# Early separate load of one weight block for the first gate step of the FFN, with its combinations reordered

A Trainium2 kernel in raw Bass, reviewed for correctness before it was run.

## The reference

~~~python
import jax, jax.numpy as jnp
from jax import lax
import numpy as np
D_MODEL = 2048
BATCH = 1
SEQ = 512
DEPTH = 1
DEC_BATCH = 1
DEC_SEQ = 32
PAST_LEN = 256
CHUNK = 64
N_META = 16
MIX_WIDTH = D_MODEL
HEAD_DIM = 128
ATTN_WIDTH = MIX_WIDTH // 2
CONV_WIDTH = MIX_WIDTH - ATTN_WIDTH
N_HEADS = ATTN_WIDTH // HEAD_DIM
CONV_GROUP = 128
CONV_K = 3
D_FF = ((8 * D_MODEL // 3 + 255) // 256) * 256
IN_WIDTH = 3 * ATTN_WIDTH + 3 * CONV_WIDTH
SPLITS = [ATTN_WIDTH, 2 * ATTN_WIDTH, 3 * ATTN_WIDTH, 3 * ATTN_WIDTH + CONV_WIDTH, 3 * ATTN_WIDTH + 2 * CONV_WIDTH]
Q_BLOCK = 128
EPS = 1e-6
SB_SCALE = HEAD_DIM ** -0.5
kernel_name = "hymba_stickbreak_shortconv_stream_step"
def rms_norm(x, g):
    xf = x.astype(jnp.float32)
    y = xf * lax.rsqrt(jnp.mean(xf * xf, axis=-1, keepdims=True) + EPS)
    return (y * g.astype(jnp.float32)).astype(x.dtype)
def group_rms_norm(x, g, group):
    shp = x.shape
    n_grp = shp[-1] // group
    y = rms_norm(x.reshape(shp[:-1] + (n_grp, group)), g.reshape(n_grp, group))
    return y.reshape(shp)
def sb_attend(q, k, v, q_pos, k_pos):
    z = jnp.einsum('bqhd,bkhd->bhqk', q, k).astype(jnp.float32) * SB_SCALE
    visible = (k_pos[None, :] < q_pos[:, None])[None, None]
    log_1m_beta = jnp.where(visible, jax.nn.log_sigmoid(-z), 0.0)
    after = lax.cumsum(log_1m_beta, axis=3, reverse=True) - log_1m_beta
    w = jnp.where(visible, jnp.exp(jax.nn.log_sigmoid(z) + after), 0.0)
    return jnp.einsum('bhqk,bkhd->bqhd', w.astype(v.dtype), v)
def sb_attention_prompt(q, k, v):
    b, n, h, dh = q.shape
    n_blk = -(-n // Q_BLOCK)
    pad = n_blk * Q_BLOCK - n
    padw = ((0, 0), (0, pad), (0, 0), (0, 0))
    qp, kp, vp = jnp.pad(q, padw), jnp.pad(k, padw), jnp.pad(v, padw)
    pos = jnp.arange(n_blk * Q_BLOCK)
    q_blocks = qp.reshape(b, n_blk, Q_BLOCK, h, dh).transpose(1, 0, 2, 3, 4)
    pos_blocks = pos.reshape(n_blk, Q_BLOCK)
    out = lax.map(lambda a: sb_attend(a[0], kp, vp, a[1], pos), (q_blocks, pos_blocks))
    return out.transpose(1, 0, 2, 3, 4).reshape(b, n_blk * Q_BLOCK, h, dh)[:, :n]
def sb_attention_cached(q, k, v, k_cache, v_cache):
    p, t = k_cache.shape[1], q.shape[1]
    keys = jnp.concatenate([k_cache.astype(k.dtype), k], axis=1)
    vals = jnp.concatenate([v_cache.astype(v.dtype), v], axis=1)
    return sb_attend(q, keys, vals, p + jnp.arange(t), jnp.arange(p + t))
def short_conv(u, state, w):
    t = u.shape[1]
    ext = jnp.concatenate([state.astype(u.dtype), u], axis=1)
    y = sum(ext[:, i:i + t] * w[i].astype(u.dtype) for i in range(CONV_K))
    return y, ext[:, -(CONV_K - 1):]
def layer(h, attend, conv_state, w_in, w_out, conv_w, g_pre_mix, g_post_mix, g_attn_out,
          g_conv_out, g_pre_ffn, g_post_ffn, w_gate, w_up, w_down):
    b, t, _ = h.shape
    xn = rms_norm(h, g_pre_mix)
    proj = jnp.einsum('btd,de->bte', xn, w_in)
    q, k, v, gate_b, gate_c, conv_in = jnp.split(proj, SPLITS, axis=-1)
    q = q.reshape(b, t, N_HEADS, HEAD_DIM)
    k = k.reshape(b, t, N_HEADS, HEAD_DIM)
    v = v.reshape(b, t, N_HEADS, HEAD_DIM)
    attn = attend(q, k, v).reshape(b, t, ATTN_WIDTH)
    conv_y, conv_last = short_conv(gate_c * conv_in, conv_state, conv_w)
    mix = jnp.concatenate([group_rms_norm(attn, g_attn_out, HEAD_DIM),
                           group_rms_norm(gate_b * conv_y, g_conv_out, CONV_GROUP)], axis=-1)
    h = h + rms_norm(jnp.einsum('bte,ed->btd', mix, w_out), g_post_mix)
    xf = rms_norm(h, g_pre_ffn)
    ff = jax.nn.silu(jnp.einsum('btd,df->btf', xf, w_gate)) * jnp.einsum('btd,df->btf', xf, w_up)
    h = h + rms_norm(jnp.einsum('btf,fd->btd', ff, w_down), g_post_ffn)
    return h, k, v, conv_last
def setup_inputs(seed: int = 0) -> dict:
    key = jax.random.key(seed)
    ks = jax.random.split(key, 20)
    f32 = jnp.float32
    def nrm(k, shape, scale):
        return jax.random.normal(k, shape, f32) * scale
    def gain(k, shape):
        return 1.0 + 0.05 * jax.random.normal(k, shape, f32)
    return {
        "x_prompt": nrm(ks[0], (BATCH, SEQ, D_MODEL), 1.0),
        "x_sample": nrm(ks[1], (DEC_BATCH, DEC_SEQ, D_MODEL), 1.0),
        "cache_k": nrm(ks[2], (DEPTH, DEC_BATCH, PAST_LEN, N_HEADS, HEAD_DIM), 1.0),
        "cache_v": nrm(ks[3], (DEPTH, DEC_BATCH, PAST_LEN, N_HEADS, HEAD_DIM), 1.0),
        "state_conv": nrm(ks[4], (DEPTH, DEC_BATCH, CONV_K - 1, CONV_WIDTH), 1.0),
        "meta": nrm(ks[5], (N_META, D_MODEL), 1.0),
        "w_in": nrm(ks[6], (DEPTH, D_MODEL, IN_WIDTH), D_MODEL ** -0.5),
        "w_out": nrm(ks[7], (DEPTH, MIX_WIDTH, D_MODEL), MIX_WIDTH ** -0.5),
        "conv_w": nrm(ks[8], (DEPTH, CONV_K, CONV_WIDTH), CONV_K ** -0.5),
        "g_pre_mix": gain(ks[9], (DEPTH, D_MODEL)),
        "g_post_mix": gain(ks[10], (DEPTH, D_MODEL)),
        "g_attn_out": gain(ks[11], (DEPTH, ATTN_WIDTH)),
        "g_conv_out": gain(ks[12], (DEPTH, CONV_WIDTH)),
        "g_pre_ffn": gain(ks[13], (DEPTH, D_MODEL)),
        "g_post_ffn": gain(ks[14], (DEPTH, D_MODEL)),
        "w_gate": nrm(ks[15], (DEPTH, D_MODEL, D_FF), D_MODEL ** -0.5),
        "w_up": nrm(ks[16], (DEPTH, D_MODEL, D_FF), D_MODEL ** -0.5),
        "w_down": nrm(ks[17], (DEPTH, D_FF, D_MODEL), D_FF ** -0.5),
    }
def reference(x_prompt, x_sample, cache_k, cache_v, state_conv, meta, w_in, w_out, conv_w,
              g_pre_mix, g_post_mix, g_attn_out, g_conv_out, g_pre_ffn, g_post_ffn,
              w_gate, w_up, w_down):
    b = x_prompt.shape[0]
    hp = jnp.concatenate([jnp.broadcast_to(meta.astype(x_prompt.dtype)[None], (b, N_META, D_MODEL)),
                          x_prompt], axis=1)
    hs = x_sample
    zero_conv = jnp.zeros((b, CONV_K - 1, CONV_WIDTH), hp.dtype)
    kp_l, vp_l, cp_l, ks_l, vs_l, cs_l = [], [], [], [], [], []
    for l in range(DEPTH):
        params = (w_in[l], w_out[l], conv_w[l], g_pre_mix[l], g_post_mix[l], g_attn_out[l],
                  g_conv_out[l], g_pre_ffn[l], g_post_ffn[l], w_gate[l], w_up[l], w_down[l])
        hp, kp, vp, cp = layer(hp, sb_attention_prompt, zero_conv, *params)
        kc, vc = cache_k[l], cache_v[l]
        hs, ks_, vs_, cs_ = layer(hs, lambda q, k, v: sb_attention_cached(q, k, v, kc, vc),
                                  state_conv[l], *params)
        kp_l.append(kp); vp_l.append(vp); cp_l.append(cp)
        ks_l.append(ks_); vs_l.append(vs_); cs_l.append(cs_)
    y_prompt = hp[:, N_META:]
    y_sample = hs
    new_k_prompt = jnp.stack(kp_l)
    new_v_prompt = jnp.stack(vp_l)
    new_conv_prompt = jnp.stack(cp_l)
    new_k_sample = jnp.stack(ks_l)
    new_v_sample = jnp.stack(vs_l)
    new_conv_sample = jnp.stack(cs_l)
    return (y_prompt, y_sample, new_k_prompt, new_v_prompt, new_conv_prompt,
            new_k_sample, new_v_sample, new_conv_sample)
_drawn_inputs = setup_inputs
def setup_inputs(seed=0):
    import zlib
    import numpy as np
    out = dict(_drawn_inputs(seed))
    spreads = {}
    factors = {}
    for name, (base, spread) in spreads.items():
        noise = np.random.default_rng([zlib.crc32(name.encode()), seed]).standard_normal(out[name].shape)
        drawn = base * np.exp(spread * noise) if base else spread * noise
        out[name] = __import__('jax').numpy.asarray(drawn.astype(out[name].dtype))
    for name, factor in factors.items():
        out[name] = (out[name] * factor).astype(out[name].dtype)
    return out
~~~

## The kernel before

This version passed the check below.

Parts that the change does not touch are left out, as marked.

~~~python
from contextlib import ExitStack
import concourse.bass as bass
from concourse import mybir
F32 = mybir.dt.float32
F32R = mybir.dt.float32r
ALU = mybir.AluOpType
ACT = mybir.ActivationFunctionType
P = 128
EPS = 1e-6
def build_layer(nc, x_prompt, x_sample, cache_k, cache_v, state_conv, meta, w_in, w_out, conv_w,
                g_pre_mix, g_post_mix, g_attn_out, g_conv_out, g_pre_ffn, g_post_ffn,
                w_gate, w_up, w_down,
                y_prompt, y_sample, new_k_prompt, new_v_prompt, new_conv_prompt,
                new_k_sample, new_v_sample, new_conv_sample, h_scratch):
    D = x_prompt.shape[2]
    SEQ = x_prompt.shape[1]
    NMETA = meta.shape[0]
    TP = NMETA + SEQ
    TS = x_sample.shape[1]
    T = TP + TS
    HALF = T // 2
    LATE = slice(NMETA, T)
    LHALF = (T - NMETA) // 2
    KC = D // P
    HEADS = cache_k.shape[3]
    GROUPS = conv_w.shape[2] // P
    PAST = cache_k.shape[2]
    DFF = w_gate.shape[2]
    TAIL = TP % P
    MAIN = TP - TAIL
    QB = MAIN // P
    SCALE = float(P) ** -0.5
    assert ((T - NMETA) % 4, QB, TAIL, TS, PAST, HEADS, GROUPS) == (0, 4, 16, 32, 2 * P, 8, 8)
    TK = 8
    LEAD = 3
    SLOTS = 4
    PAIR_T = 12
    FRONT = 4
    FRONT_T = 2 * FRONT
    IN_T = FRONT_T + PAIR_T * GROUPS // 2
    QKV_STEPS = 3 * HEADS // 2
    IN_STEPS = QKV_STEPS - FRONT // 2
    OUT_T = 4 * KC + 6
    CH_OUT = IN_T // 2
    T_OUT = IN_T
    T_FF = IN_T + OUT_T
    KH = KC // 2
    TH = (T - NMETA) // 2
    TL = 2 * TH
    FF = DFF // P
    STEPS = FF
    RING_T = 4
# ... lines 53 to 55 left out
    KBS = [4, 4, 4, 4, 3, 3]
    NQ = KC // 4
    DSTEPS = NQ * len(KBS)
    ALL = STEPS + DSTEPS
    XD = 12
    assert 2 * sum(KBS) == FF and KH == 8 and TL == T - NMETA and max(KBS) == 4
    BANK = 512
# ... lines 63 to 65 left out
    ZW = B3 + queries_of[3]
    BC = B1 + queries_of[1]
    BNN = BC + 2 * TS
    BTT = BNN + TS
# ... lines 70 to 72 left out
    C_STATE, C_CONVW = 0, 16
    C_PREMIX, C_POSTMIX = 40, 56
    C_ATTN, C_CONV = 72, 80
    C_PREFFN, C_POSTFFN = 88, 104
    NCOL = 120
    with ExitStack() as ctx:
        slab = ctx.enter_context(nc.sbuf_tensor("slab", [P, 212736 // 4], F32))
# ... lines 80 to 82 left out
        def sem(name):
            return ctx.enter_context(nc.semaphore(name))
# ... lines 85 to 90 left out
        RAW = 2 * TK * P
# ... lines 92 to 134 left out
        XS_AT = {A11: 0, A12: 2, A22: 1, S3: 3, S1: 4, S4: 5, S2: 6}
# ... lines 136 to 146 left out
        IN_S_AT = {S2: 173056, S3: 190976, S1: 137216, S4: 155136}
# ... lines 148 to 159 left out
        XD_AT = [0, 1, 4, 5, 2, 3, 6, 7, 8, 9, 10, 11]
        HID_OF = {A11: 1, A12: 2, S2: 5, S3: 0, S1: 4, A22: 3, S4: 6}
# ... lines 162 to 164 left out
        LASTC = KC - 4
# ... lines 166 to 172 left out
        ff_scr = [nc.dram_tensor(f"ff_{part}_scr", (P, 7, FF // 2, TH), F32, kind="Internal").ap()
                  for part in ("hi", "lo")]
        qkv_scr = nc.dram_tensor("qkv_scr", (P, QKV_STEPS, 2, T), F32, kind="Internal").ap()
# ... lines 176 to 179 left out
        H_NEAR = 12
# ... lines 181 to 187 left out
        XQ = 4
        XQ_N = D // XQ
        SQUARES = XQ * (QB + 1)
# ... lines 191 to 194 left out
        ps = ctx.enter_context(nc.psum_tensor("ps", [P, 8, 512], F32))
# ... lines 196 to 235 left out
        hi_ready = sem("hi_ready")
        lo_ready = sem("lo_ready")
        first_used = sem("first_used")
        chunk_done = sem("chunk_done")
# ... lines 240 to 295 left out
        panel_loaded = [sem(f"panel_loaded{j}") for j in range(3)]
        second_loaded = sem("second_loaded")
        in_loaded = panel_loaded + [second_loaded]
        t_made = sem("t_made")
        tile_hi = sem("tile_hi")
        tile_lo = sem("tile_lo")
# ... lines 302 to 341 left out
        UNITS = (QB + 1) * (KC // 4)
# ... lines 343 to 352 left out
        WIDER = 8
# ... lines 354 to 377 left out
        SUMS_STEP = (SQUARES + 2) // 3
# ... lines 379 to 404 left out
        MIX_ORDER = list(range(7)) + [8, 9, 10, 7] + list(range(11, KC))
# ... lines 406 to 409 left out
        def round_weights(phase, k):
            t = tile_no(phase, k)
            nc.scalar.wait_ge(*raw_loaded(phase, k))
            if FRONT_T <= t < FRONT_T + SLOTS:
                nc.scalar.wait_ge(in_done, last_in_slot(t % SLOTS) + 1)
            elif out_tile(phase, k) >= 4 * KC + SLOTS:
                nc.scalar.wait_ge(product_done, k - SLOTS + 1)
            elif not known(t) or t >= SLOTS:
                nc.scalar.wait_ge(*tile_used(phase, k - SLOTS))
            nc.scalar.copy(w_hi[:, k % SLOTS, :], raw_slot(phase, k)).then_inc(hi_ready, 1)
        def rest_of_weights(phase, k, engine=nc.vector):
            t = tile_no(phase, k)
            engine.wait_ge(hi_ready, t + 1)
            engine.tensor_tensor(w_lo[:, k % SLOTS, :], raw_slot(phase, k),
                                 w_hi[:, k % SLOTS, :].bitcast(F32), ALU.subtract).then_inc(lo_ready, 1)
        def multiply(slot, nk, width, col, x_hi, x_lo, x_at, out, ks, first, last):
            half = out.shape[2]
            token = T - 2 * half
            hi = w_hi[:, slot, :].rearrange("p (k n) -> p k n", k=nk)
            lo = w_lo[:, slot, :].rearrange("p (k n) -> p k n", k=nk)
            for k in ks:
                for w, x, begins, ends in ((hi, x_hi, first and k == 0, False), (hi, x_lo, False, False),
                                           (lo, x_hi, False, last and k == nk - 1)):
                    for h in range(2):
                        mm = nc.tensor.matmul(out[:, h, :], w[:, k, col:col + width],
                                              x[:, x_at + k, token + h * half:token + (h + 1) * half],
                                              start=begins, stop=ends)
            return mm
        w_in_v = w_in[0].rearrange("(k p) n -> p k n", p=P)
        w_out_v = w_out[0].rearrange("(k p) n -> p k n", p=P)
        gate_up = [w[0].rearrange("(k p) n -> p k n", p=P) for w in (w_gate, w_up)]
        w_down_v = w_down[0].rearrange("(j h p) n -> p h j n", h=2, p=P)
        LAST = STEPS - 1
        first_pair = [sum(KBS[:b]) for b in range(len(KBS) + 1)]
        PRE = 6
        EARLY_TILES = [(2, 0, 0), (2, 1, 0), (1, 0, 0), (1, 1, 0), (1, 0, 1), (1, 1, 1)]
        PLAIN = 2
        PLAIN_RING = 4
        HALF_DONE = PRE + PLAIN_RING
        PLAIN_DONE = HALF_DONE + 8
        def products_by(step, q):
            return 7 * step + q + 3
        def ring(step, q):
            return q + 2 if step == PLAIN else 7 * step + q - 12
        def step_of(i):
            return (PLAIN, i - 2) if i < 9 else divmod(i + 12, 7)
        assert products_by(PLAIN, T2) == PLAIN_DONE + 1 and ring(PLAIN, T2) == PLAIN_RING
        assert ring(PLAIN, B22) == 8 and ring(PLAIN + 1, B11) == 9
        def slot_left(i):
            return {0: HALF_DONE + 1, 1: HALF_DONE + 2, 2: HALF_DONE + 5, 3: HALF_DONE + 6}.get(i, i + 15)
        def tokens_of(t):
            return slice(NMETA + t * TH, NMETA + (t + 1) * TH)
        def panel_of(step, half):
            before = 16 * (FRONT_T // 4 + IN_STEPS)
            if step == 0:
                return ((panels[0], panel_loaded[0], before + 16) if half == 0
                        else (second_panel, second_loaded, before + 16))
            load = 2 * step + half
            slot = (4 - load) % 3
            return panels[slot], panel_loaded[slot], before + 16 * ((load - 4) // 3 + 1 + (slot == 0))
        def tile_shape(step):
            return (KH, P) if step < STEPS else (KBS[(step - STEPS) // NQ], 2 * P)
        def in_tile(flat, step):
            k, n = tile_shape(step)
            return flat[:, 0:k * n].rearrange("p (k n) -> p k n", n=n)
        def panel_view(step, half):
            k, n = tile_shape(step)
            flat = panel_of(step, half)[0][:, :, :].rearrange("p k n -> p (k n)")
            return flat[:, 0:2 * k * n].rearrange("p (k n) -> p k n", n=2 * n)
        def block_of_weights(step, half, n):
            width = tile_shape(step)[1]
            return panel_view(step, half)[:, :, n * width:(n + 1) * width]
        def t2_of(step):
            return in_tile(t2_raw[:, :, :].rearrange("p k n -> p (k n)"), step)
        def raw_tile(i):
            if i < PLAIN_RING:
                return block_of_weights(0, i % 4 // 2, i % 2)
            step, q = step_of(i)
            if q == T2:
                return t2_of(step)
            half, n = {B11: (0, 0), T1: (0, 0), T3: (0, 1), B21: (1, 0), T4: (1, 0), B22: (1, 1)}[q]
            return block_of_weights(step, half, n)
        def tile_of(tiles, i):
            return in_tile(tiles[:, i % RING_T, :], 0 if i < PLAIN_RING else step_of(i)[0])
        def step_bank(step, letter):
            if step == PLAIN:
                return ps[:, {"a": 2, "c": 3, "b": 7}[letter], 0:TH]
# ... lines 497 to 507 left out
        AW = HEADS * P
# ... lines 509 to 513 left out
        def _(sp):
# ... lines 515 to 524 left out
            def load(phase, k, src):
                t = tile_no(phase, k)
                o = out_tile(phase, k)
                if o == 4 * KC + 5:
                    sp.wait_ge(lo_ready, t - 3)
                    sp.wait_ge(ms_ready, 4)
                elif o >= WIDER + 4:
                    sp.wait_ge(lo_ready, t - 3)
                elif o >= WIDER + 2:
                    sp.wait_ge(norm_summed, HEADS + GROUPS)
                elif t < FRONT_T:
                    if t >= 4:
                        sp.wait_ge(lo_ready, t - 3)
                else:
                    sp.wait_ge(lo_ready, t - 1)
                dst = raw_slot(phase, k).rearrange("p (k n) -> p k n", k=src.shape[-2])
                sp.dma_start(dst, src).then_inc(raw_loaded(phase, k)[0], 16)
# ... lines 542 to 547 left out
            HEAD_COLS = (2 * AW, AW, 0)
# ... lines 549 to 553 left out
            def load_x_again(k):
# ... lines 555 to 558 left out
                if j == 0:
                    sp.dma_start(x_again[0:NMETA, :], meta[:, f]).then_inc(x_reloaded, 16)
                    sp.dma_start(x_again[NMETA:P, :], xp[0:P - NMETA, f]).then_inc(x_reloaded, 16)
                elif j < QB:
                    sp.dma_start(x_again[:, :], xp[j * P - NMETA:(j + 1) * P - NMETA, f]).then_inc(x_reloaded, 16)
                else:
                    sp.dma_start(x_again[0:TAIL, :], xp[SEQ - TAIL:SEQ, f]).then_inc(x_reloaded, 16)
                    sp.dma_start(x_again[TAIL:TAIL + TS, :], x_sample[0][:, f]).then_inc(x_reloaded, 16)
            def load_in_tile(j, b):
                if j:
                    sp.wait_ge(in_lo, 7 * (j - 1) + {IN_B11: T1, IN_B12: T3, IN_B21: T4, IN_B22: B22}[b] + 1)
                else:
                    sp.wait_ge(lo_ready, FRONT_T - 3 + b)
                s = j + FRONT // 2
                half, n = {IN_B11: (0, 0), IN_B12: (0, 1), IN_B21: (1, 0), IN_B22: (1, 1)}[b]
# ... lines 574 to 604 left out
                    load((4, q, T_OUT), k, w_out_v[:, TK * (k % 2):TK * (k % 2 + 1),
                                                   at_col + k // 2 * P:at_col + (k // 2 + 1) * P])
            for q in range(2):
                load_out(q)
            sp.wait_ge(mixed, HEADS + GROUPS)
            sp.wait_ge(conv_stored, 32)
            sp.wait_ge(k_stored, 48 * HEADS)
            sp.wait_ge(v_stored, 48 * HEADS)
            sp.wait_ge(h_stored, 16 * KC)
            for q in range(2, KC):
                load_out(q)
                if q < 6:
                    c0 = 4 * (q - 2)
                    sp.dma_start(resid[:, c0:c0 + 4, :], h_scr[:, c0:c0 + 4, :]).then_inc(h_loaded, 16)
            for k in range(PRE):
                step, half, n = EARLY_TILES[k]
                at_col = step // 2 * 2 * P + n * P
                load((4, KC, T_OUT), k, gate_up[step % 2][:, TK * half:TK * (half + 1), at_col:at_col + P])
            def load_panel(step, half):
                _, loaded, _ = panel_of(step, half)
                if step < STEPS:
                    src = gate_up[step % 2][:, KH * half:KH * (half + 1), step // 2 * 2 * P:(step // 2 + 1) * 2 * P]
                else:
                    b, m = (step - STEPS) // NQ, (step - STEPS) % NQ
                    src = w_down_v[:, half, first_pair[b]:first_pair[b + 1], 4 * P * m:4 * P * (m + 1)]
                sp.dma_start(panel_view(step, half), src).then_inc(loaded, 16)
            sp.wait_ge(lo_ready, T_FF - 2)
            load_panel(0, 0)
            load_panel(0, 1)
            def store_hidden(j):
                sp.wait_ge(hid_split, j + 1)
                for part, src in enumerate((hid_hi, hid_lo)):
                    sp.dma_start(ff_scr[part][:, :, j, :], src[:, :, :].bitcast(F32)).then_inc(hid_stored, 16)
            for step in range(PLAIN, ALL):
                if step == PLAIN:
                    sp.wait_ge(tile_lo, 2)
                elif step == PLAIN + 1:
                    sp.wait_ge(xs_lo, 9)
                else:
                    sp.wait_ge(tile_lo, ring(step - 2, B22) + 1)
                load_panel(step, 0)
                if step == PLAIN:
                    sp.wait_ge(xs_lo, 9)
                else:
                    sp.wait_ge(tile_lo, ring(step - 1, T1) + 1)
                load_panel(step, 1)
                if step == LAST + 3:
                    store_hidden(FF // 2 - 1)
                if step > 3 and step % 2 == 0 and step // 2 - 2 < FF // 2 - 1:
                    store_hidden(step // 2 - 2)
                if step == ALL - NQ + 1:
                    sp.wait_ge(product_done, products_by(ALL - NQ - 1, B22))
                    sp.dma_start(h2_back[:, :, :], h_scr[:, :, LATE]).then_inc(h2_back_loaded, 16)
            for u in range(UNITS):
                g, j = u // (QB + 1), u % (QB + 1)
                n, f = rows_of(j), slice(4 * P * g, 4 * P * (g + 1))
                sp.wait_ge(y_made, u + 1)
                out = y_prompt[0][j * P:(j + 1) * P, f] if j < QB else y_sample[0][:, f]
                sp.dma_start(out, y_tok[0:n, j, f]).then_inc(y_stored, 16)
            sp.wait_ge(y_stored, 16 * UNITS)
        @block.tensor
        def _(pe):
            acts = (act_hi, act_lo)
            halves_of_tile = (list(range(TK // 2)), list(range(TK // 2, TK)))
            def chunk(phase, k, no, points, late=False):
                if no == FRONT:
                    pe.wait_ge(in_added, in_adds(IN_STEPS - 1, B21))
                elif no == FRONT + 1:
                    pe.wait_ge(in_added, in_adds(IN_STEPS - 1, T4))
                    pe.wait_ge(in_copied, in_copies(IN_STEPS - 1, B22))
                elif no >= 2:
                    pe.wait_ge(chunk_copied, no - 1)
                out = (acc_late if late else acc)[(k // 2) % 2]
                for half in range(2):
                    pe.wait_ge(lo_ready, tile_no(phase, k + half) + 1)
                    for part in range(2):
                        mm = multiply((k + half) % SLOTS, TK, P, 0, *acts, TK * half, out,
                                      halves_of_tile[part], half == 0, half == 1)
                        if part == 0:
                            points[2 * half]()
                    mm.then_inc((first_used, chunk_done)[half], 1)
                    points[2 * half + 1]()
            def turn(out, src, n):
                return nc.tensor.transpose(out, src, ident[0:n, 0:n])
            pe.wait_ge(const_ready, 4)
            for c in range(KC + 3):
# ... lines 691 to 705 left out
                if c >= 3:
                    k = c - 3
                    if k % TK == 0:
                        pe.wait_ge(lo_ready, k // TK + 1)
                    pe.wait_ge(x_ready, k + 1)
                    mm = multiply(k // TK, TK, P, 0, act_hi, act_lo, k // TK * TK, acc[0], [k % TK],
# ... lines 712 to 907 left out
            for at in range(KC + lag):
                for e, n in ((0, at), (1, at - lag)):
# ... lines 910 to 912 left out
                    if c % TK == 0:
                        pe.wait_ge(lo_ready, T_OUT + 2 * e + c // TK + 1)
                    if e == 0:
                        pe.wait_ge(*mix_chunk(c))
# ... lines 917 to 919 left out
            for e in range(2, 2 * KC):
# ... lines 921 to 924 left out
                for half in range(2):
                    pe.wait_ge(lo_ready, T_OUT + 2 * e + half + 1)
                    out_part(e, half, list(range(TK)))
                if e == KC:
# ... lines 929 to 934 left out
            def pre_product(k):
                step, half, n = EARLY_TILES[k]
                out = plain_bank(1, 0, n) if step == 1 else step_bank(PLAIN, "ac"[half])
                pe.wait_ge(lo_ready, T_OUT + 4 * KC + k + 1)
                pe.wait_ge(xs_lo, 3 if half else 2)
                pe.wait_ge(out_copied, 2 * KC)
# ... lines 941 to 995 left out
            for step in range(PLAIN, STEPS):
                j = step // 2
                for q in range(7):
# ... lines 999 to 1004 left out
                    if step == PLAIN + 1 and q in (B11, B21):
                        pe.wait_ge(hid_made, 1)
                    elif q == B11:
                        pe.wait_ge(*((silu_made, 4 * j), (c12_up, j - 1))[step % 2])
                    elif q == B21:
                        pe.wait_ge(c11_made, step - 3)
                    if q == T2:
# ... lines 1012 to 1094 left out
        def _(act):
            A = nc.scalar.activation
# ... lines 1097 to 1199 left out
            def in_tile_high(i):
# ... lines 1201 to 1205 left out
                if q in (B11, B21):
                    act.wait_ge(*in_arrived(j, IN_B11 if q == B11 else IN_B21))
                elif q != B22:
                    act.wait_ge(in_t_made, 4 * j + {T1: 1, T2: 2, T3: 3, T4: 4}[q])
                nc.scalar.copy(w_hi[:, i % SLOTS, :], in_raw_tile(q)).then_inc(in_hi, 1)
# ... lines 1211 to 1345 left out
                A(h2_sq[t][:, 4 * g:4 * g + 4, :], h, ACT.Square).then_inc(h2_squared, 1)
                act.dma_start(h_scr[:, 4 * g:4 * g + 4, tokens_of(t)], h).then_inc(h2_stored, 16)
            act.wait_ge(mixed, end)
            for e in range(2 * KC):
                t, n, q = e // KC, e % KC, e // 2
                if n == KC - 1:
                    load_log_table(1)
                for half in range(2):
                    ahead = 2 * e + half + LEAD
                    if 2 * e + half >= 2 and e < 2 * KC - 1:
                        round_weights((4, ahead // 4, T_OUT), ahead % 4)
                if e in (3, 5, 7, 9):
                    mix_high_late((e - 3) // 2)
                act.wait_ge(chunk_done, CH_OUT + e + 1)
                if n >= 2:
                    act.wait_ge(sq_added, (KC - 1) * t + n - 1)
                A(squares[n % 2][:, t * TH:(t + 1) * TH], ps[:, n % 4, 0:TH], ACT.Square).then_inc(sq_made, 1)
                if e == KC:
                    make_rstd(1)
                if e in (KC + 4, KC + 6):
                    for g in range(2):
                        square_stream(0, e - KC - 4 + g)
                if e == KC + 9:
                    make_rstd(2)
                if e == KC + 11:
                    x_high(xs[A11], x_block(0, KH // 2, 0), x_normed, 2, n=KH // 2)
                if e == KC + 12:
                    x_high(xs[A11], x_block(KH // 2, KH // 2, 0), x_normed, 2, k=KH // 2, n=KH // 2)
                if e == KC + 13:
                    x_high(xs[A12], x_block(KH, KH, 0), x_normed, 4)
            for ahead in range(4 * KC + LEAD - 2, 4 * KC + SLOTS):
                round_weights((4, ahead // 4, T_OUT), ahead % 4)
            def tile_high(i):
                if i < PLAIN_RING:
                    act.wait_ge(*panel_of(0, i // 2)[1:])
                    act.wait_ge(h2_made, 5 + i // 2)
                else:
                    step, q = step_of(i)
                    act.wait_ge(product_done, slot_left(i - RING_T))
                    if q in (B11, B21):
                        act.wait_ge(*panel_of(step, q)[1:])
                    elif q != B22:
                        act.wait_ge(t_made, 4 * (step - PLAIN) + {T1: 1, T2: 2, T3: 3, T4: 4}[q])
                nc.scalar.copy(tile_of(t_hi, i), raw_tile(i)).then_inc(tile_hi, 1)
            make_rstd(3)
            for g in range(4):
                if g < PRE - SLOTS:
                    round_weights((4, KC, T_OUT), SLOTS + g)
                square_stream(1, g)
                for i in ((), (0, 1), (2,), (3,))[g]:
                    tile_high(i)
            load_log_table(2)
            make_rstd(4)
            for k in (0, KH // 2):
                act.wait_ge(x_normed, 5 + k // 4)
                x_high(xs_a21, x_block(k, KH // 2, 1), rstd_ready, 5, k=k, n=KH // 2)
            for k in (0, KH // 2):
                x_high(xs[A22], x_block(KH + k, KH // 2, 1), x_normed, 7 + k // 4, k=k, n=KH // 2)
            def silu(block, ready):
                act.wait_ge(*ready)
                A(block, block, ACT.Silu).then_inc(silu_made, 1)
            def finish_gate(step, j):
                silu(quarter(gate, 1, 0), (c21_made, step - 1))
                act.wait_ge(product_done, products_by(step, B22))
                A(quarter(gate, 0, 1), step_bank(step, "a"), ACT.Silu).then_inc(silu_made, 1)
            def copy_out(out, step, q, letter, made):
                act.wait_ge(product_done, q + 1 if step == PLAIN and q == B11 else products_by(step, q))
                if step % 2:
                    act.wait_ge(hid_made, step // 2)
                elif step > PLAIN:
                    act.wait_ge({B11: c11_made, T2: c21_made, T3: c22_made}[q], step - 3)
                A(out[step % 2][:, :], step_bank(step, letter), ACT.Copy).then_inc(made, 1)
            def round_hidden(j):
                act.wait_ge(hid_summed, 4 * (j + 1))
                if j:
                    act.wait_ge(hid_stored, 32 * j)
                nc.scalar.copy(hid_hi[:, :, :], hid[:, :, :]).then_inc(hid_rounded, 1)
            def load_hidden(i):
                b, q = i // 7, i % 7
                act.wait_ge(hid_stored, 32 * first_pair[b + 1])
                for part in range(2):
                    act.dma_start(xd[:, XD_AT[i % XD], part, 0:KBS[b], :].bitcast(F32),
                                  ff_scr[part][:, HID_OF[q], first_pair[b]:first_pair[b + 1], :])\
                        .then_inc(xd_loaded[i % XD], 16)
            def load_hidden_after(step, q):
                first = []
                if step == LAST:
                    first = {0: (0, 1), 1: (2, 3), 3: (6,), 6: (4, 5)}.get(q, ())
                elif step == STEPS + 2 and 0 <= q < 5:
                    first = (7 + q,)
                for i in first:
# ... lines 1437 to 1449 left out
            act.wait_ge(tile_lo, PLAIN_RING)
            act.wait_ge(lo_ready, T_FF)
            x_high(xs[S2], x_block(0, KH, 0), s_made, 3)
            act.wait_ge(product_done, HALF_DONE + 4)
# ... lines 1454 to 1535 left out
        def _(dve):
            V = nc.vector
# ... lines 1538 to 1655 left out
            def in_combine(j, q):
                b11, b12, b21, b22 = (in_raw[:, b, :] for b in (IN_B11, IN_B12, IN_B21, IN_B22))
                t2 = in_t2[:, :]
                if q == T1:
                    dve.wait_ge(*in_arrived(j, IN_B11))
# ... lines 1661 to 1664 left out
                if q == T4:
                    dve.wait_ge(in_t_made, 4 * j + 2)
                out, x, y = {T1: (b11, b12, b11), T2: (t2, b22, b11), T3: (b12, b22, b12), T4: (b21, b21, t2)}[q]
                V.tensor_tensor(out, x, y, ALU.subtract).then_inc(in_t_made, 1)
            def in_s_rest(x, n):
# ... lines 1670 to 1842 left out
                    mix_rest_late((e - 4) // 2)
                dve.wait_ge(sq_made, e + 1)
                V.tensor_scalar(wide_c[:, n, tokens_of(t)], ps[:, n % 4, 0:TH], column(n + C_POSTMIX), None, ALU.mult)\
                    .then_inc(out_copied, 1)
                if e in (KC + 1, KC + 2):
                    for g in range(2):
                        scale_mix(0, 2 * (e - KC - 1) + g)
                if e in (KC + 3, KC + 5):
                    for g in range(2):
                        add_mix(0, e - KC - 3 + g)
                if e == KC + 7:
                    fold_squares(0)
                if e == KC + 8:
                    for level in range(1, 4):
                        fold_squares(level)
                if e == KC + 10:
                    dve.wait_ge(rstd_ready, 3)
                    dve.wait_ge(h2_stored, 16 * 4)
                    normalize(0, 0, 4)
                    normalize(0, 4, 4)
                if e == KC + 11:
                    normalize(0, 8, 4)
                    normalize(0, 12, 4)
                if e == KC + 12:
                    x_rest(xs[A11], 1, x_block(0, 0, 0, KH // 2), n=KH // 2)
                if e == KC + 13:
                    x_rest(xs[A11], 2, x_block(0, 0, KH // 2, KH // 2), k=KH // 2, n=KH // 2)
                if e == KC + 14:
                    x_rest(xs[A12], 3, x_block(KH, 0))
            for ahead in range(4 * KC + LEAD - 2, 4 * KC + SLOTS):
                rest_of_weights((4, ahead // 4, T_OUT), ahead % 4)
            def tile_rest(i):
                dve.wait_ge(tile_hi, i + 1)
                V.tensor_tensor(tile_of(t_lo, i), raw_tile(i), tile_of(t_hi, i).bitcast(F32), ALU.subtract)\
                    .then_inc(tile_lo, 1)
            def combine(step, q):
                b11, b12 = (block_of_weights(step, 0, n) for n in range(2))
                b21, b22 = (block_of_weights(step, 1, n) for n in range(2))
                t2 = t2_of(step)
                if q == T1 and step == PLAIN:
                    dve.wait_ge(*panel_of(step, 0)[1:])
                if q == T2:
                    dve.wait_ge(*panel_of(step, 1)[1:])
                    dve.wait_ge(t_made, 4 * (step - PLAIN) + 1)
                if q == T4:
                    dve.wait_ge(t_made, 4 * (step - PLAIN) + 2)
                out, x, y = {T1: (b11, b12, b11), T2: (t2, b22, b11), T3: (b12, b22, b12), T4: (b21, b21, t2)}[q]
                V.tensor_tensor(out, x, y, ALU.subtract).then_inc(t_made, 1)
            a11, a21 = (x_block(0, t) for t in range(2))
            a12, a22 = (x_block(KH, t) for t in range(2))
            for g in range(-1, 4):
                if g + 1 < 4:
                    scale_mix(1, g + 1)
                if g >= 0:
                    add_mix(1, g)
                    if g < PRE - SLOTS:
                        rest_of_weights((4, KC, T_OUT), SLOTS + g)
            dve.wait_ge(h2_made, 8)
            for i in range(PLAIN_RING):
                tile_rest(i)
            dve.wait_ge(rstd_ready, 5)
            dve.wait_ge(h2_stored, 16 * 8)
            for c in (0, 4, 8):
                normalize(1, c, 4)
            for k in (0, KH // 2):
                x_rest(xs_a21, 4 + k // 4, x_block(0, 1, k, KH // 2), k=k, n=KH // 2)
            normalize(1, 12, 4)
            for k in (0, KH // 2):
                x_rest(xs[A22], 6 + k // 4, x_block(KH, 1, k, KH // 2), k=k, n=KH // 2)
            dve.wait_ge(xs_lo, 7)
            V.tensor_tensor(a22, a21, a22, ALU.add).then_inc(s_made, 1)
            dve.wait_ge(s_made, 1)
            V.tensor_tensor(a21, a11, a21, ALU.subtract).then_inc(s_made, 1)
            dve.wait_ge(s_made, 2)
            V.tensor_tensor(a11, a22, a11, ALU.subtract).then_inc(s_made, 1)
            dve.wait_ge(s_made, 3)
            V.tensor_tensor(a12, a12, a11, ALU.subtract).then_inc(s_made, 1)
            x_rest(xs[S2], 8, a11)
            combine(PLAIN, T1)
            x_rest(xs[S3], 9, a21)
            combine(PLAIN, T2)
            combine(PLAIN, T3)
            tile_rest(ring(PLAIN, T2))
            def sum_of(step, up, t, n):
                return up[1][:, :] if step % 2 else quarter(gate, t, n)
            def c11(step):
                dve.wait_ge(product_done, B21 + 1 if step == PLAIN else products_by(step, B21))
                dve.wait_ge(m1_copied, step - 1)
                if step >= 2 and step % 2 == 0:
                    dve.wait_ge(hid_made, step // 2)
                V.tensor_tensor(sum_of(step, m1, 0, 0), step_bank(step, "c"), m1[step % 2][:, :], ALU.add)\
                    .then_inc(c11_made, 1)
            def c22(step):
                dve.wait_ge(product_done, products_by(step, T1))
                dve.wait_ge(m7_copied, step - 1)
                V.tensor_tensor(sum_of(step, m7, 1, 1), step_bank(step, "a"), m7[step % 2][:, :], ALU.add)\
                    .then_inc(c22_made, 1)
            def c21(step):
                dve.wait_ge(product_done, products_by(step, T4))
                dve.wait_ge(u2_copied, step - 1)
                V.tensor_tensor(sum_of(step, u2, 1, 0), step_bank(step, "b"), u2[step % 2][:, :], ALU.add)\
                    .then_inc(c21_made, 1)
            def times_gate(step):
                dve.wait_ge(product_done, products_by(step, B22))
                dve.wait_ge(silu_made, 4 * (step // 2 + 1))
                if 1 < step < LAST:
                    dve.wait_ge(hid_stored, 32 * (step // 2))
                out = quarter(gate if step == LAST else hid, 0, 1)
                V.tensor_tensor(out, step_bank(step, "a"), quarter(gate, 0, 1), ALU.mult).then_inc(c12_up, 1)
            def times_gate_rest(step):
                dve.wait_ge(c21_made, step - 1)
                if step == LAST:
                    dve.wait_ge(hid_stored, 32 * (step // 2))
                    dve.wait_ge(c12_up, FF // 2 - 1)
                    V.tensor_copy(quarter(hid, 0, 1), quarter(gate, 0, 1))
                V.tensor_tensor(quarter(hid, 0, 0), m1[1][:, :], quarter(gate, 0, 0), ALU.mult)
                V.tensor_tensor(quarter(hid, 1, 1), m7[1][:, :], quarter(gate, 1, 1), ALU.mult)
                V.tensor_tensor(quarter(hid, 1, 0), u2[1][:, :], quarter(gate, 1, 0), ALU.mult).then_inc(hid_made, 1)
            d21, d11, d12, d22, s1, s2, s4 = (hid[:, h, :] for h in range(7))
            def hidden_sums(j):
                dve.wait_ge(hid_made, j + 1)
                V.tensor_tensor(s1, d21, d22, ALU.add).then_inc(hid_summed, 1)
                dve.wait_ge(hid_summed, 4 * j + 1)
                V.tensor_tensor(d21, d11, d21, ALU.subtract).then_inc(hid_summed, 1)
# ... lines 1967 to 1981 left out
            for step in range(PLAIN, STEPS):
                after_up = step % 2 == 0 and step > PLAIN
                tile_rest(ring(step, T3))
                if step == PLAIN:
                    x_rest(xs[S1], 10, a22)
                combine(step, T4)
                if after_up:
                    times_gate(step - 1)
# ... lines 1990 to 2005 left out
                tile_rest(ring(step + 1, B11))
                combine(step + 1, T1)
                c22(step)
                combine(step + 1, T2)
                tile_rest(ring(step + 1, B21))
                c21(step)
                combine(step + 1, T3)
                tile_rest(ring(step + 1, T2))
            def take_down(d, q):
# ... lines 2015 to 2021 left out
                if before is not None:
                    dve.wait_ge(y_added, 7 * d + before + 1)
                elif d >= NQ:
                    dve.wait_ge(y_added, 7 * (d - NQ) + 7)
                if before is None and d < NQ:
# ... lines 2027 to 2029 left out
            for d in range(DSTEPS):
# ... lines 2031 to 2037 left out
                tile_rest(ring(step, T3))
                combine(step, T4)
                if d == 0:
                    times_gate(LAST)
# ... lines 2042 to 2055 left out
                if more:
                    tile_rest(ring(step + 1, B11))
                    combine(step + 1, T1)
                take_down(d, T1)
                if more:
                    combine(step + 1, T2)
                    tile_rest(ring(step + 1, B21))
                take_down(d, T4)
                if more:
                    combine(step + 1, T3)
                    tile_rest(ring(step + 1, T2))
            take_down(DSTEPS - 1, B22)
# ... lines 2068 to 2090 left out
        def _(pool):
            G = nc.gpsimd
# ... lines 2093 to 2127 left out
_INS = ["x_prompt", "x_sample", "cache_k", "cache_v", "state_conv", "meta", "w_in", "w_out", "conv_w",
        "g_pre_mix", "g_post_mix", "g_attn_out", "g_conv_out", "g_pre_ffn", "g_post_ffn",
        "w_gate", "w_up", "w_down"]
def kernel(**inputs):
# ... lines 2132 to 2137 left out
    args = [nc.dram_tensor(n, a.shape, _mybir.dt.from_np(a.dtype), kind="ExternalInput").ap()
# ... lines 2139 to 2146 left out
    for i, shape in enumerate(outs):
        args.append(nc.dram_tensor(f"out_{i}_dram", shape, _mybir.dt.float32, kind="ExternalOutput").ap())
    args.append(nc.dram_tensor("h_scratch", (128, d // 128, tp + ts), _mybir.dt.float32, kind="Internal").ap())
# ... lines 2150 to 2153 left out
~~~

## The change

In the FFN's first seven-product gate step (`PLAIN`), T2 and T3 need block b22, but the second weight panel is loaded only after `xs_lo` reaches 9. The change loads b22 of that step directly into the `t2` buffer as soon as the raw-weight slot is free, signalled on `second_loaded`. The vector engine then makes T1, T3 and T2 in that order, with T2 computed in place over b22, before it rounds the S3 block. Only T4 and the B22 tile still wait for the full second panel, and a helper `t_by` gives the new `t_made` counts.

~~~diff
--- before.py
+++ after.py
@@ -450,8 +450,11 @@
         def products_by(step, q):
             return 7 * step + q + 3
         def ring(step, q):
             return q + 2 if step == PLAIN else 7 * step + q - 12
+        def t_by(step, q):
+            nth = {T1: 1, T3: 2, T2: 3, T4: 4} if step == PLAIN else {T1: 1, T2: 2, T3: 3, T4: 4}
+            return 4 * (step - PLAIN) + nth[q]
         def step_of(i):
             return (PLAIN, i - 2) if i < 9 else divmod(i + 12, 7)
         assert products_by(PLAIN, T2) == PLAIN_DONE + 1 and ring(PLAIN, T2) == PLAIN_RING
         assert ring(PLAIN, B22) == 8 and ring(PLAIN + 1, B11) == 9
@@ -643,8 +646,11 @@
                 else:
                     sp.wait_ge(tile_lo, ring(step - 2, B22) + 1)
                 load_panel(step, 0)
                 if step == PLAIN:
+                    sp.wait_ge(lo_ready, T_FF - 1)
+                    sp.dma_start(t2_of(PLAIN), gate_up[0][:, KH:2 * KH, PLAIN * P + P:PLAIN * P + 2 * P])\
+                      .then_inc(second_loaded, 16)
                     sp.wait_ge(xs_lo, 9)
                 else:
                     sp.wait_ge(tile_lo, ring(step - 1, T1) + 1)
                 load_panel(step, 1)
@@ -1384,9 +1390,11 @@
                     act.wait_ge(product_done, slot_left(i - RING_T))
                     if q in (B11, B21):
                         act.wait_ge(*panel_of(step, q)[1:])
                     elif q != B22:
-                        act.wait_ge(t_made, 4 * (step - PLAIN) + {T1: 1, T2: 2, T3: 3, T4: 4}[q])
+                        act.wait_ge(t_made, t_by(step, q))
+                    elif step == PLAIN:
+                        act.wait_ge(*panel_of(step, 1)[1:])
                 nc.scalar.copy(tile_of(t_hi, i), raw_tile(i)).then_inc(tile_hi, 1)
             make_rstd(3)
             for g in range(4):
                 if g < PRE - SLOTS:
@@ -1881,12 +1889,19 @@
                 t2 = t2_of(step)
                 if q == T1 and step == PLAIN:
                     dve.wait_ge(*panel_of(step, 0)[1:])
                 if q == T2:
-                    dve.wait_ge(*panel_of(step, 1)[1:])
-                    dve.wait_ge(t_made, 4 * (step - PLAIN) + 1)
+                    if step > PLAIN:
+                        dve.wait_ge(*panel_of(step, 1)[1:])
+                    dve.wait_ge(t_made, t_by(step, T1))
+                if q == T3 and step == PLAIN:
+                    dve.wait_ge(second_loaded, panel_of(0, 1)[2] + 16)
                 if q == T4:
-                    dve.wait_ge(t_made, 4 * (step - PLAIN) + 2)
+                    if step == PLAIN:
+                        dve.wait_ge(*panel_of(step, 1)[1:])
+                    dve.wait_ge(t_made, t_by(step, T2))
+                if step == PLAIN:
+                    b22 = t2
                 out, x, y = {T1: (b11, b12, b11), T2: (t2, b22, b11), T3: (b12, b22, b12), T4: (b21, b21, t2)}[q]
                 V.tensor_tensor(out, x, y, ALU.subtract).then_inc(t_made, 1)
             a11, a21 = (x_block(0, t) for t in range(2))
             a12, a22 = (x_block(KH, t) for t in range(2))
@@ -1917,12 +1932,11 @@
             V.tensor_tensor(a11, a22, a11, ALU.subtract).then_inc(s_made, 1)
             dve.wait_ge(s_made, 3)
             V.tensor_tensor(a12, a12, a11, ALU.subtract).then_inc(s_made, 1)
             x_rest(xs[S2], 8, a11)
-            combine(PLAIN, T1)
+            for q in (T1, T3, T2):
+                combine(PLAIN, q)
             x_rest(xs[S3], 9, a21)
-            combine(PLAIN, T2)
-            combine(PLAIN, T3)
             tile_rest(ring(PLAIN, T2))
             def sum_of(step, up, t, n):
                 return up[1][:, :] if step % 2 else quarter(gate, t, n)
             def c11(step):
~~~

## The check

The check is the build for the chip, then a run in the instruction-level simulator with its race detector on. The run must end, and the outputs must be finite and agree with the reference within bounds. The ways it can end:

A. it passes
B. a data race: two accesses to the same memory (SBUF, PSUM or DRAM) that nothing orders, a PSUM bank conflict among them
C. a semaphore race: a wait that different increments can meet, or an increment or clear that is not ordered with a wait and can change what the wait sees
D. deadlock or hang: instructions wait on each other for ever, whether the build finds the cycle, the simulator stops, or the run times out
E. NaN or inf turns up in an output or on the way
F. wrong values: finite, but they differ from the reference by more than the check allows
G. a read of memory that was never written or still holds another tile's data, or an access out of bounds
H. the build refuses the kernel: no space, an operand or instruction that the hardware rules do not allow, or a check of the builder such as low-precision accumulation
I. the chip stops the program with an error

## The review, before the run

**Source slice and shape.** `PLAIN` is 2, so `PLAIN * P + P : PLAIN * P + 2 * P` is columns 3P to 4P of `w_gate`, rows KH to 2KH. `load_panel(2, 1)` takes columns 2P to 4P, and n = 1 of that is the same block. `t2_of(PLAIN)` is [128, 8, 128], which matches. Safe.

**Algebra.** With `b22 = t2`, T1 is b12 − b11 into b11. T3 is t2 − b12 into b12, and T2 is t2 − T1 into t2. T3 must precede T2 and follow T1, and the loop `(T1, T3, T2)` does that. Values are unchanged.

**t_made.** The vector engine's order gives T1 = 1, T3 = 2, T2 = 3, T4 = 4, as in `t_by`. `tile_high` uses the same helper. T2 waits for T1 and T4 waits for T2 (count 3). Later steps keep 1, 2, 3, 4. Safe.

**Same-engine overwrites.** T3 overwrites b12, which T1 reads, without a wait between them. T2 overwrites t2, which T3 reads, with a wait only for T1. The earlier version already has this pattern and passed: `tile_rest(ring(step + 1, B11))` reads raw b11, and `combine(step + 1, T1)` overwrites it with no wait. Probably safe.

**Panel (2,1).** T4 now waits for it on the vector engine, before `tile_rest` of B22. The scalar engine waits for it before rounding B22. Safe.

**Deadlock.** The new DMA is issued before SP waits for `xs_lo` 9. It needs only `tile_lo` 2 and `lo_ready` 125. T1, T3 and T2 therefore finish before `x_rest(xs[S3], 9, a21)`, which supplies `xs_lo` 9. T4 comes later. No cycle was found.

**The t2 buffer.** `lo_ready` ≥ T_FF − 1 = 125 covers raw tile 124. `tile_lo` 2 follows both last `rest_of_weights` calls in vector program order, so raw tile 125 is done too. What else shares these bytes lies in omitted layout lines. The DMA now writes earlier than T2 once did, so some risk remains.

**second_loaded, the place that deserves the least trust.** Call the base count `before`.
- `load_panel(0, 1)` adds 16, and the new DMA adds another 16.
- `tile_high(2)` and `tile_high(3)` wait for `before + 16` through `act.wait_ge(*panel_of(0, i // 2)[1:])`.
- T3 waits for `before + 32`, the sum of both DMAs, which is sound.

The `before + 16` wait is sound only if the second DMA cannot start until the first has landed. Before issuing the second, SP waits for `tile_lo` 2 and `lo_ready` 125.
- `tile_lo` 2 comes from `tile_rest(1)`, which waits for `tile_hi` 2, that is `tile_high(0)` and `tile_high(1)`.
- Those two wait only on `panel_loaded[0]`, the first half of step 0, and on `h2_made`.
- `lo_ready` 125 comes from a raw weight tile and says nothing about `second_panel`.

No visible edge reaches SP from a wait on `second_loaded`. The first proof that `load_panel(0, 1)` landed would be `tile_lo` 3.

Both DMAs can therefore be in flight on one semaphore while the scalar engine waits for the intermediate count. The Trainium skill's page "DMA: Bandwidth & Descriptors" says completion is not FIFO per issuing engine. It also says a shared semaphore's count can be filled by a later DMA's early engine completions. For example, ten completions of the first and six of the second make 16, and `tile_high(2)` would then read a partly written `second_panel`.

The rest of the kernel avoids this. Panels have one semaphore per slot, hidden tiles have `xd_loaded[i % XD]`, and panels[0] is reloaded after `tile_lo` 2 precisely because tiles 0 and 1 prove its previous load. The same guard does not cover the second panel. In time the first load probably finishes earlier, so values would likely be right, but a detector based on ordering should object.

**Numerics, PSUM and build rules.** No new operand kind and no bank change. Safe.

Chances: A 0.26, B 0.10, C 0.53, D 0.02, E 0.01, F 0.03, G 0.02, H 0.02, I 0.01.

Forecast: C

## The result

The version failed with a semaphore race.

~~~text
SemaphoreRace: SP (I-594) increments semaphore 205:second_loaded from 208 to 224 and is not ordered after Activation (I-21845)'s wait for it >= 208, which can be met by SP (I-590) (incremented it to 208) and also by this update: on hardware the wait may pass after either.
~~~

## The repair

A later version passed the same check. Against the failing version:

~~~diff
--- before.py
+++ after.py
@@ -642,18 +642,19 @@
                 if step == PLAIN:
                     sp.wait_ge(tile_lo, 2)
                 elif step == PLAIN + 1:
                     sp.wait_ge(xs_lo, 9)
                 else:
                     sp.wait_ge(tile_lo, ring(step - 2, B22) + 1)
                 load_panel(step, 0)
                 if step == PLAIN:
                     sp.wait_ge(lo_ready, T_FF - 1)
+                    sp.wait_ge(tile_hi, PLAIN_RING)
                     sp.dma_start(t2_of(PLAIN), gate_up[0][:, KH:2 * KH, PLAIN * P + P:PLAIN * P + 2 * P])\
                       .then_inc(second_loaded, 16)
                     sp.wait_ge(xs_lo, 9)
                 else:
                     sp.wait_ge(tile_lo, ring(step - 1, T1) + 1)
                 load_panel(step, 1)
                 if step == LAST + 3:
                     store_hidden(FF // 2 - 1)
                 if step > 3 and step % 2 == 0 and step // 2 - 2 < FF // 2 - 1:
~~~

## Why

The fault is a second DMA added to a semaphore on which an earlier wait may still be pending. The wait's threshold lies below the sum of the two DMAs, and nothing orders the second DMA after that wait.

The message's numbers follow from the code. `before = 16 * (FRONT_T // 4 + IN_STEPS)`, with `FRONT_T` = 8, `QKV_STEPS` = 3 · 8 / 2 = 12 and `IN_STEPS` = 12 − 2 = 10. That makes `before` = 16 · 12 = 192. For step 0, half 1, `panel_of` returns `second_loaded` with `before + 16` = 208. `load_panel(0, 1)` raises the count from 192 to 208. The new DMA into `t2_of(PLAIN)`, with `.then_inc(second_loaded, 16)`, raises it from 208 to 224.

On the scalar engine, `tile_high(2)` and `tile_high(3)` run `act.wait_ge(*panel_of(0, i // 2)[1:])` with `i // 2` = 1, which is a wait for 208. These are the waits of the kind the message names; which of the two is I-21845 is not settled. The panel of step `PLAIN`, half 1, is not involved. Its load number is 5 and its slot is (4 − 5) % 3 = 2, so it uses `panel_loaded[2]`.

Before it issues the new DMA, the sync engine waits for two things that matter here:

- `sp.wait_ge(tile_lo, 2)` proves, of step 0's four tiles, 0 and 1 only. Their scalar-engine waits are on `panel_loaded[0]` and `h2_made`.
- `sp.wait_ge(lo_ready, T_FF - 1)`, that is 125, proves that raw weight tiles were split, and neither reads `second_panel`.

Neither is ordered after a wait for 208 on `second_loaded`. The new DMA can therefore be in flight while the scalar engine still waits for 208 and the first DMA has not fully landed. Sixteen increments drawn from both DMAs can then meet that wait. This is the tool's "can be met by SP (I-590) ... and also by this update".

The repair adds `sp.wait_ge(tile_hi, PLAIN_RING)` before the new DMA, with `PLAIN_RING` = 4. The scalar engine adds one to `tile_hi` per `tile_high`, in the order 0, 1, 2, 3. A count of 4 thus follows both waits for 208 and both copies behind them. When those waits pass, only the first DMA has been issued towards 208, so 208 means that `second_panel` has landed. The second increment comes afterwards.

This is a cure, since it removes the overlap itself. It closes no cycle: the visible waits of `tile_high(0)` to `tile_high(3)` are on step 0's two loads and on `h2_made`, and none of them needs the new DMA. The repaired version passed.

The rest of the change has no part in the fault and stays as it was. That covers the helper `t_by`, the order T1, T3, T2, the in-place T2, and the moved waits on the `PLAIN` panel. The vector engine's `dve.wait_ge(second_loaded, panel_of(0, 1)[2] + 16)` waits for 224, the full sum of both DMAs, and is sound.

Giving the new DMA its own semaphore, with T3 waiting on that, should also remove the ambiguity (not run). A lower threshold of 3 on `tile_hi` would prove the landing, but it would leave the wait of `tile_high(3)` unordered; whether the check would accept it is not run. The evidence does not show how close in time the two DMAs came.

## On a chip

It could do harm. The Trainium skill's page "DMA: Bandwidth & Descriptors" reports from trn2 that when two DMAs in flight share one semaphore, the later one's early completions can fill the count, and stale data was then read. Here the scalar engine could round a partly written `second_panel`; how likely that is with these timings is not shown, since the first DMA starts earlier.

## The review in hindsight

The review forecast C and found the cause. The deciding step was to list what the sync engine had waited for and ask whether any of it lay behind a wait on the shared semaphore: "No visible edge reaches SP from a wait on `second_loaded`." It also set the new DMA against the reload of `panels[0]`, where `tile_lo` 2 does prove the earlier load because tiles 0 and 1 read that panel.

Two small gaps remain. It left the count as `before`, although the printed constants give 192, so the thresholds 208 and 224 could have been named.

It also called `tile_lo` 3 the first proof that the load had landed. `tile_lo` 3 does prove it, but `tile_hi` 3 proves it earlier. Moreover `tile_high(3)` waits for the same 208, and a threshold of 3 on either does not order the new DMA after that wait. The repair waits for all four tiles on `tile_hi`.

## What to carry to other kernels

When a change adds a DMA to a semaphore already in use, list every wait on it below the new total. For each such wait, find the edge that makes the issuing engine follow it, or follow the landing of every load that it counts. A wait on other tiles or another buffer is no such edge unless what it waits for is itself ordered after that wait or that landing, even if it usually comes later in time; while both DMAs can be in flight, an intermediate count does not tell which of them has landed. It is enough to wait, before issuing, for every consumer that waits on the earlier load, as the repair did, or to use one semaphore per load in flight, as the Trainium skill's page "DMA: Bandwidth & Descriptors" advises.
